# A change to a kernel

A Trainium2 kernel in Tile for eight cores. Each change is traced through the code before it is run; then its result is given, and at the end why.

## The inputs

From the reference program:

~~~python
D_MODEL = 1024
BATCH = 1
SEQ = 256
DEPTH = 2
GRID_W = 64
CTX_LEN = 256
N_MIXERS = 2
N_ATTN_LAYERS = (DEPTH + 1) // 2
N_LRU_LAYERS = DEPTH // 2
HEAD_DIM = 64
N_HEADS = 16
N_KV_HEADS = 4
GROUP = N_HEADS // N_KV_HEADS
WINDOW = 128
ATTN_BLOCK = 128
ROPE_THETA = 10000.0
D_RNN = 1280
LRU_BLOCKS = 16
LRU_BLOCK_W = D_RNN // LRU_BLOCKS
CONV_W = 4
CONV_LEFT = 2
LRU_C = 8.0
N_EXPERTS = 64
TOP_K = 8
N_GROUPS = 8
TOPK_GROUPS = 4
D_EXPERT = 256
ROUTED_SCALE = 2.5
MOE_BLOCK = 128
RMS_EPS = 1e-6
kernel_name = 'hybrid_swa_sink_rglru_moe_dit'
~~~

The reference program's inputs, by name, type and shape, before any split over the cores:

~~~text
x: bfloat16 [1, 256, 1024]
c: bfloat16 [1, 1024]
ctx: bfloat16 [1, 256, 1024]
c_ctx: bfloat16 [1024]
ada_w: bfloat16 [2, 1024, 6144]
ada_b: bfloat16 [2, 6144]
norm1_g: bfloat16 [2, 1024]
norm2_g: bfloat16 [2, 1024]
attn_w_qkv: bfloat16 [1, 1024, 1536]
attn_w_o: bfloat16 [1, 1024, 1024]
attn_sink: bfloat16 [1, 16]
lru_w_in: bfloat16 [1, 1024, 2560]
lru_conv_w: bfloat16 [1, 4, 1280]
lru_conv_b: bfloat16 [1, 1280]
lru_wa: bfloat16 [1, 2, 16, 80, 80]
lru_ba: bfloat16 [1, 2, 1280]
lru_wx: bfloat16 [1, 2, 16, 80, 80]
lru_bx: bfloat16 [1, 2, 1280]
lru_lam: bfloat16 [1, 2, 1280]
lru_w_out: bfloat16 [1, 1280, 1024]
moe_router_w: bfloat16 [2, 1024, 64]
moe_router_bias: bfloat16 [2, 64]
moe_w_gate: bfloat16 [2, 64, 1024, 256]
moe_w_up: bfloat16 [2, 64, 1024, 256]
moe_w_down: bfloat16 [2, 64, 256, 1024]
shared_w_gate: bfloat16 [2, 1024, 256]
shared_w_up: bfloat16 [2, 1024, 256]
shared_w_down: bfloat16 [2, 256, 1024]
final_g: bfloat16 [1024]
~~~

## The kernel

This version passes the check below. Parts that the changes do not touch are left out, as marked.

~~~python
# ... lines 1 to 3 stand in the diff
BF = mybir.dt.bfloat16
F32 = mybir.dt.float32
I32 = mybir.dt.int32
AF = mybir.ActivationFunctionType
OP = mybir.AluOpType
AX = mybir.AxisListType
ALL = [list(range(8))]
CORES = ("core_a", "core_b", "hbm")
EPS = 1e-6
# ... lines 13 to 15 left out
def input_shard_spec():
    return {
# ... lines 18 to 28 left out
        "lru_lam": (None, None, CORES),
        "lru_w_out": (None, CORES, None),
    }
def _tables():
    inv = np.exp(-np.log(10000.0) * np.arange(16, dtype=np.float32) / 16)
    t = np.arange(256)
    row, col = (t // 64).astype(np.float32), (t % 64).astype(np.float32)
    cs = np.zeros((2, 128, 256), np.float32)
    for p in range(128):
# ... lines 38 to 55 stand in the diff
    cs_np, cm_np = _tables()
    cs_d = nc.inline_tensor(cs_np, name="ropecs")
    cm_d = nc.inline_tensor(cm_np, name="cmats")
    with (
        tc.sbuf_pool(name="sb", bufs=1) as sb,
        tc.sbuf_pool(name="wt", bufs=1) as wt,
        tc.sbuf_pool(name="work", bufs=1) as wk,
        tc.psum_pool(name="psum", bufs=1) as pp,
# ... lines 64 to 125 stand in the diff
            nc.sync.dma_start(out=wo[h][:], in_=ins["attn_w_o"][0].rearrange("(c p) n -> p c n", p=128)[:, 4 * h:4 * h + 4])
        sgu, sdn = [], []
        for l in range(2):
            sdn.append(wt.tile([128, 2, 1024], BF, tag="sdn", bufs=1, name=f"sdn{l}"))
        def load_shared(l):
            sgu.append(wt.tile([128, 8, 512], BF, tag="wgu", bufs=6, name=f"sgu{l}"))
            nc.sync.dma_start(out=sgu[l][:, :, 0:256], in_=ins["shared_w_gate"][l].rearrange("(c p) n -> p c n", p=128))
            nc.sync.dma_start(out=sgu[l][:, :, 256:512], in_=ins["shared_w_up"][l].rearrange("(c p) n -> p c n", p=128))
            nc.sync.dma_start(out=sdn[l][:], in_=ins["shared_w_down"][l].rearrange("(c p) n -> p c n", p=128))
        wgu, wdn, stgs = {}, {}, []
        def stage(l):
            stgs.append((wt.tile([128, 8, 512], BF, tag="wgu", bufs=6, name=f"stgu{l}"), wt.tile([128, 2, 1024], BF, tag="wdn", bufs=8, name=f"stdn{l}")))
# ... lines 138 to 152 left out
        load_ada(1)
        win = wt.tile([128, 8, 2, 160], BF, name="win")
        for g in range(2):
            nc.sync.dma_start(out=win[:, :, g], in_=ins["lru_w_in"][0].rearrange("(c p) n -> p c n", p=128)[:, :, bass.ds(pid * 160 + 1280 * g, 160)])
        wout = wt.tile([80, 2, 1024], BF, name="wout")
        nc.sync.dma_start(out=wout[:], in_=ins["lru_w_out"][0].rearrange("(n c) d -> c n d", c=80))
        load_shared(1)
        for e in range(4):
# ... lines 161 to 185 stand in the diff
        hk = sb.tile([80, 4], F32, name="hk")
        nhk = sb.tile([80, 4], F32, name="nhk")
        nc.vector.tensor_scalar(out=hk[:], in0=kk[:], scalar1=-4.0, scalar2=None, op0=OP.mult)
# ... lines 189 to 211 stand in the diff
            mv = md[:].rearrange("p r (a b) -> p (r a) b", b=2)
            mods.append(mv)
        def gather(dst, src):
            with tc.collective(replica_groups=ALL, shared_outs=[dst[:]], sems=1) as cc:
                (s,) = cc.sems
                inc = cc.remote_dma_broadcast_einops(dst[:], src, remote_sem=s, repeat="R p f -> S p R f")
                cc.wait_inc(s, inc, acquire=[dst[:]])
        def alltoall(dst, src):
            with tc.collective(replica_groups=ALL, shared_outs=[dst[:]], sems=1) as cc:
# ... lines 221 to 235 stand in the diff
                                           in1=colA[:, g0:g0 + 8].unsqueeze(2).to_broadcast([128, 8, 2]), op0=OP.add, op1=OP.mult)
            return A
        def bc(v, nv, n):
            return v.unsqueeze(3).to_broadcast([128, 8, nv, n])
# ... lines 240 to 288 stand in the diff
        nc.scalar.copy(vv[:], pv[:])
# ... lines 290 to 325 stand in the diff
        for m in range(8):
            for r in range(8):
                nc.tensor.matmul(py[:, m, :], wo[r // 4][:, r % 4, 128 * m:128 * m + 128], oR[:, r, :], start=(r == 0), stop=(r == 7))
# ... lines 329 to 357 stand in the diff
                for c in range(8):
                    nc.tensor.matmul(p_[:, j, :], wg[:, c, 128 * j:128 * j + 128], xg(c), start=(c == 0), stop=(c == 7))
            sg_ = wk.tile([128, 2, C], BF, name="sge", bufs=2)
            nc.scalar.activation(sg_[:], p_[:, 0:2, :], AF.Silu)
            act = sb.tile([128, 2, C], BF, tag="acte", bufs=6, name="act" + nm)
            nc.vector.tensor_tensor(out=act[:], in0=sg_[:], in1=p_[:, 2:4, :], op=OP.mult)
            for h in range(2):
                q_ = ps([C, 512], tag="t", bufs=2)
                for j in range(2):
                    nc.tensor.matmul(q_[:], act[:, j, :], wd[:, j, 512 * h:512 * h + 512], start=(j == 0), stop=(j == 1))
                if h == 0:
                    nc.scalar.activation(y[:, 0:512], q_[:], AF.Copy, scale=wcol)
# ... lines 370 to 378 stand in the diff
            xb = sb.tile([128, 8, C], BF, tag="xb", name="xb" + nm)
            for h in range(2):
                p_ = ps([128, 4, C])
                for c in range(4):
                    for t in range(NT):
                        nc.tensor.matmul(p_[:, c, :], hall[:, t, 512 * h + 128 * c:512 * h + 128 * c + 128], Pb[:, t, :], start=(t == 0), stop=(t == NT - 1))
                nc.vector.tensor_copy(out=xb[:, 4 * h:4 * h + 4, :], in_=p_[:])
            pw_ = ps([C, 1], tag="t", bufs=2)
# ... lines 387 to 390 left out
            PTb = sb.tile([C, NT, 128], BF, tag="PTf" if nm[0] == "f" else "PTb", name="PTb" + nm)
            pt_ = ps([C, NT, 128], BF)
            for t in range(NT):
                nc.tensor.transpose(pt_[:, t, :], Pb[:, t, :], idb)
            nc.vector.tensor_copy(out=PTb[:], in_=pt_[:])
            yb_ = sb.tile([C, 1024], BF, tag="ybf" if nm[0] == "f" else "yb9", name="yb" + nm)
            swiglu_block(lambda c: xb[:, c, :], stg[0], stg[1], C, wb[:], nm, yb_)
            return yb_, PTb
        def moe(l, x_in, nv, T):
# ... lines 400 to 410 stand in the diff
                for c in range(4):
                    nc.tensor.transpose(pt_[:, c, :], hb16[:, 4 * i + c, :], idb)
                (nc.vector.tensor_copy if i else nc.scalar.copy)(out=hn[:, 512 * i:512 * i + 512], in_=pt_[:].rearrange("t c p -> t (c p)"))
            hall = sb.tile([128, NT, 1024], BF, tag="hT", name=f"hall{l}")
            with tc.collective(replica_groups=ALL, shared_outs=[hall[:]], sems=1) as cc:
                (s,) = cc.sems
# ... lines 417 to 427 stand in the diff
            se = wk.tile([T, 64], F32, name=f"se{l}")
            nc.vector.tensor_tensor(out=se[:], in0=sco[:], in1=rbias[0:T, l, :], op=OP.add)
            g8 = wk.tile([T, 8, 8], F32, name=f"g8{l}")
            for g in range(8):
                nc.vector.max(out=g8[:, g, :], in_=se[:, 8 * g:8 * g + 8])
            gsc = wk.tile([T, 3, 8], F32, name=f"gsc{l}")
            nc.vector.tensor_tensor(out=gsc[:, 0, :], in0=g8[:, :, 0], in1=g8[:, :, 1], op=OP.add)
# ... lines 435 to 446 left out
            with tc.collective(replica_groups=ALL, shared_outs=[wr[:]], sems=1) as cc:
                (s,) = cc.sems
                inc = cc.remote_dma_broadcast_einops(wr[:], wn[:], remote_sem=s, rearrange="R (t p) (S e) -> S (R p) t e", sizes={"p": 16, "e": 8})
# ... lines 450 to 452 left out
            pq = ps([128, NT + 1, 8])
# ... lines 454 to 461 left out
            P = sb.tile([128, NT, 8, C], BF, tag="X", name=f"P{l}")
            PT = sb.tile([C, 8, NT, 128], BF, tag="xn", name=f"PT{l}")
            for e in range(8):
                for t in range(NT):
                    (nc.vector if (e + t) % 4 else nc.gpsimd).tensor_scalar(out=P[:, t, e, :], in0=iota1[:, 0:C], scalar1=pos[:, t, e:e + 1], scalar2=None, op0=OP.is_equal)
            pg = ps([128, 4, T])
            for j in range(4):
                for c in range(8):
                    nc.tensor.matmul(pg[:, j, :], sgu[l][:, c, 128 * j:128 * j + 128], hb16[:, c, :], start=(c == 0), stop=(c == 7))
            sg = wk.tile([128, 2, T], F32, name=f"sg{l}")
# ... lines 472 to 483 stand in the diff
            r1 = wk.tile([128, 4], F32, name=f"r1{l}")
            ri = sb.tile([128, 2], I32, name=f"ri{l}")
            hot = wk.tile([128, 8], F32, name=f"hot{l}")
            nc.vector.scalar_tensor_tensor(out=rem[:], in0=cnt[:], scalar=8.0, in1=iota8[:], op0=OP.mult, op1=OP.add)
            nc.vector.tensor_reduce(out=r1[:, 0:1], in_=rem[:], op=OP.max, axis=AX.X)
            nc.vector.tensor_scalar(out=hot[:], in0=rem[:], scalar1=r1[:, 0:1], scalar2=None, op0=OP.is_equal)
            nc.vector.scalar_tensor_tensor(out=rem[:], in0=hot[:], scalar=-float(C) if EXTRA[l] else 0.0, in1=cnt[:], op0=OP.mult, op1=OP.add)
            nc.vector.tensor_reduce(out=r1[:, 1:2], in_=rem[:], op=OP.max, axis=AX.X)
            nc.vector.tensor_scalar(out=ri[:, 0:1], in0=r1[:, 1:2], scalar1=float(C), scalar2=None, op0=OP.is_gt)
            stg = stgs[l]
            if EXTRA[l]:
# ... lines 495 to 505 left out
                nc.vector.tensor_reduce(out=w9[:], in_=wh[:], op=OP.max, axis=AX.X)
            wsl = wk.tile([C, 8], F32, name=f"wsl{l}")
            ys = []
            for g in range(2):
                xg = sb.tile([128, 8, 4, C], BF, tag="xg", bufs=2, name=f"xg{l}{g}")
                for c in range(8):
                    p_ = ps([128, 4, C])
# ... lines 513 to 525 stand in the diff
                yg = sb.tile([C, 4, 1024], BF, tag="xg", bufs=2, name=f"yg{l}{g}")
                for e in range(4):
                    swiglu_block(lambda c: xg[:, c, e, :], wgu[l, 4 * g + e], wdn[l, 4 * g + e], C, wsl[:, 4 * g + e:4 * g + e + 1], f"{l}_{4 * g + e}", yg[:, e])
                    ys.append((yg[:, e], PT[:, 4 * g + e]))
# ... lines 530 to 536 stand in the diff
            nc.gpsimd.memset(fx[:], 0.0)
            flag = nc.values_load(ri[0:1, 0:1], min_val=0, max_val=1)
            with tc.If(flag > 0):
                posf = wk.tile([128, NT, 8], F32, name=f"posf{l}")
                wrf = wk.tile([128, NT, 8], BF, name=f"wrf{l}")
                nc.vector.tensor_copy(out=wrf[:], in_=wr[:])
                if EXTRA[l]:
                    nc.vector.tensor_scalar(out=posf[:], in0=pos[:], scalar1=float(2 * C), scalar2=10000.0, op0=OP.is_le, op1=OP.mult)
# ... lines 545 to 548 left out
                for w in range(1, -(-N // C)):
                    with tc.For_i(0, 8, 1) as i:
                        pw1 = wk.tile([128, NT], F32, name=f"pw1{l}")
                        nc.vector.tensor_scalar(out=pw1[:], in0=posf[:, :, bass.ds(i, 1)].rearrange("p t o -> p (t o)"), scalar1=-float(C * w), scalar2=None, op0=OP.add)
                        ww1 = wk.tile([128, NT], BF, name=f"ww1{l}")
                        nc.vector.tensor_copy(out=ww1[:], in_=wrf[:, :, bass.ds(i, 1)].rearrange("p t o -> p (t o)"))
                        yf, PTf = one_block(l, i, pw1, ww1, iota1[:, 0:C], hall, NT, C, stg, f"f{l}")
                        for m in range(8):
# ... lines 557 to 563 stand in the diff
                snd, rcv = snd2[:, half], rcv2[:, half]
                for mm in range(4):
                    m = 4 * half + mm
                    p_ = ps([128, NT, 8, 16])
                    for i, (y, pt_) in enumerate(ys):
                        nc.tensor.matmul(p_[:], y[:, 128 * m:128 * m + 128], pt_, start=(i == 0), stop=(i == len(ys) - 1))
                    nc.vector.tensor_tensor(out=snd[:, :, mm, :].rearrange("p s (t q) -> p t s q", q=16), in0=p_[:],
# ... lines 571 to 579 stand in the diff
            load_gu(1, e)
# ... lines 581 to 591 stand in the diff
        gel = sb.tile([80, 2, 256], F32, name="gel")
        uf = sb.tile([80, 2, 2, 256], F32, name="uf", tag="fx")
        ub = sb.tile([80, 2, 512], BF, name="ub", tag="hn")
        for n in range(2):
            pg = ps([80, 8, 32])
            for c in range(8):
                nc.tensor.matmul(pg[:], win[:, c, 0, 80 * n:80 * n + 80], hv[:, c, :, 0:32], start=(c == 0), stop=(c == 7))
            pu = ps([80, 2, 256], tag="s", bufs=2)
# ... lines 600 to 616 left out
        hs = {}
        tra = sb.tile([80, 4, 512], F32, tag="xg", bufs=2, name="tra")
        tia = sb.tile([80, 4, 512], F32, tag="xg", bufs=2, name="tia")
# ... lines 620 to 623 left out
        for n in range(2):
            uff = uf[:, n].rearrange("p s t -> p (s t)")
            for d in range(2):
                i4 = 2 * d + n
                pr = ps([80, 512], tag="t", bufs=2)
# ... lines 629 to 643 left out
        for n, d, aa, ti, vv_ in parts:
# ... lines 645 to 647 left out
            hh = hhf[:, i4, :]
# ... lines 649 to 660 left out
        for m in range(8):
            p_ = ps([128, 8, 32])
# ... lines 663 to 665 left out
        yrcv = sb.tile([128, 8, 256], BF, name="yrcv", tag="hT")
        alltoall(yrcv, ysnd[:].rearrange("p s m t -> p s (m t)"))
        py2 = ps([128, 8, 32])
        for r in range(8):
# ... lines 670 to 678 stand in the diff
        on = sb.tile([32, 1024], BF, name="on")
        nc.vector.tensor_copy(out=on[:], in_=pt[:].rearrange("p c t -> p (c t)"))
        for h in range(2):
            og = sb.tile([32, 8, 512], BF, name=f"og{h}", tag="X" if h else "xn")
            gather(og, on[:, 512 * h:512 * h + 512])
            nc.sync.dma_start(out=outs[0][0].rearrange("(r p) d -> p r d", p=32)[:, :, 512 * h:512 * h + 512], in_=og[:])
~~~

## The check

Each version is built for the chip and then run in the instruction-level simulator with its race detector on. The run must end, and the outputs must be finite and agree with the reference within bounds. A version can fail by a data race, a semaphore race, a deadlock, NaN or inf, wrong values, a read of memory that it has not written, or a refusal by the build. The simulator fills memory that was never written with NaN and refuses most reads of bytes that still belong to an earlier tile. Tile gives a tile its slot at its first write; tiles of one tag take their slots in the order in which the code first writes them, while other ready work may be reordered; a deadlock over slots is found when the kernel is built.

## Change 1, to the kernel above

~~~diff
--- before.py
+++ after.py
@@ -1,3 +1,4 @@
+import ml_dtypes
 import numpy as np
 import concourse.bass as bass
 from concourse import mybir
@@ -38,18 +39,12 @@
         d = p % 64
         ang = (row if d < 32 else col) * inv[d % 16]
         cs[0, p], cs[1, p] = np.cos(ang), np.sin(ang)
-    rot = np.zeros((128, 128), np.float32)
-    for m in range(128):
-        if m % 32 < 16:
-            rot[m + 16, m] = -1.0
-        else:
-            rot[m - 16, m] = 1.0
     i = np.arange(128)
     msk = np.zeros((128, 256), np.float32)
     msk[:, 0:128] = np.where(i[None, :] <= i[:, None], 0.0, -BIG)
     msk[:, 128:256] = np.where(i[None, :] >= i[:, None], 0.0, -BIG)
     tri = (i[:, None] <= i[None, :]).astype(np.float32)
-    return cs, np.concatenate([np.eye(128, dtype=np.float32), rot, msk, tri], axis=1)
+    return cs, np.concatenate([np.eye(128, dtype=np.float32), msk, tri], axis=1).astype(ml_dtypes.bfloat16)
 def kernel(tc, ins, outs):
     nc = tc.nc
     pid = nc.partition_id()
@@ -64,62 +59,59 @@
     ):
         def ps(shape, dt=F32, tag="m", bufs=3):
             return pp.tile(shape, dt, tag=tag, bufs=bufs, name="ps_" + tag)
-        cmf = sb.tile([128, 640], F32, name="cmf", tag="fx")
-        nc.scalar.dma_start(out=cmf[:], in_=cm_d[:, :])
-        rowsA = sb.tile([128, 128], BF, name="rowsA")
-        nc.vector.memset(rowsA[:], 0.0)
-        nc.sync.dma_start(out=rowsA[0:8, :], in_=ins["c"][0, :].rearrange("(c p) -> c p", p=128))
-        nc.sync.dma_start(out=rowsA[8:16, :], in_=ins["c_ctx"][:].rearrange("(c p) -> c p", p=128))
-        ada = []
-        for l in range(2):
-            ada.append([])
+        cmb = sb.tile([128, 2, 8], BF, name="cmb")
+        nc.sync.dma_start(out=cmb[:, 0], in_=ins["c"][0, :].rearrange("(p c) -> p c", c=8))
+        nc.scalar.dma_start(out=cmb[:, 1], in_=ins["c_ctx"][:].rearrange("(p c) -> p c", c=8))
+        cm = sb.tile([128, 512], BF, name="cm")
+        nc.scalar.dma_start(out=cm[:], in_=cm_d[:, :])
+        ada = [[], []]
         def load_ada(l):
             for h in range(2):
                 t = wt.tile([128, 4, 768], BF, tag="wgu", bufs=6, name=f"ada{l}{h}")
-                nc.sync.dma_start(out=t[:], in_=ins["ada_w"][l].rearrange("(c p) n -> p c n", p=128)[:, 4 * h:4 * h + 4])
+                nc.sync.dma_start(out=t[:], in_=ins["ada_w"][l].rearrange("(p c) n -> p c n", c=8)[:, 4 * h:4 * h + 4])
                 ada[l].append(t)
-        load_ada(0)
-        for l in range(2):
-            nc.scalar.dma_start(out=rowsA[16 + 6 * l:22 + 6 * l, :], in_=ins["ada_b"][l].rearrange("(c p) -> c p", p=128))
-            nc.scalar.dma_start(out=rowsA[28 + 8 * l:36 + 8 * l, :], in_=ins["norm1_g"][l].rearrange("(c p) -> c p", p=128))
-            nc.scalar.dma_start(out=rowsA[44 + 8 * l:52 + 8 * l, :], in_=ins["norm2_g"][l].rearrange("(c p) -> c p", p=128))
-        nc.scalar.dma_start(out=rowsA[60:68, :], in_=ins["final_g"][:].rearrange("(c p) -> c p", p=128))
         X = sb.tile([128, 4, 1024], BF, name="X", tag="X")
         nc.sync.dma_start(out=X[:, 0:2], in_=ins["x"][0].rearrange("(i p) d -> p i d", p=128))
+        load_ada(0)
+        adab = sb.tile([1, 2, 768], BF, name="adab", tag="yb9")
+        nc.scalar.dma_start(out=adab[:], in_=ins["ada_b"][:, :].rearrange("(o l) n -> o l n", o=1))
+        rowsA = sb.tile([64, 128], BF, name="rowsA")
+        nc.vector.memset(rowsA[:], 0.0)
+        nc.scalar.dma_start(out=rowsA[0:16, :], in_=ins["norm1_g"][:, :].rearrange("l (c p) -> (l c) p", p=128))
+        nc.scalar.dma_start(out=rowsA[16:32, :], in_=ins["norm2_g"][:, :].rearrange("l (c p) -> (l c) p", p=128))
+        nc.scalar.dma_start(out=rowsA[32:40, :], in_=ins["final_g"][:].rearrange("(c p) -> c p", p=128))
         nc.sync.dma_start(out=X[:, 2:4], in_=ins["ctx"][0].rearrange("(i p) d -> p i d", p=128))
+        wqkv = ins["attn_w_qkv"][0].rearrange("(c p) n -> p c n", p=128)
+        wq = sb.tile([128, 2, 8, 128], BF, name="wq", tag="xg", bufs=2)
+        wk2 = sb.tile([128, 2, 8, 128], BF, name="wk2", tag="xg", bufs=2)
+        wv = sb.tile([128, 8, 64], BF, name="wv", tag="PTb")
+        kvh = pid // 2
+        nc.sync.dma_start(out=wq[:, 0], in_=wqkv[:, :, bass.ds(pid * 128, 128)])
+        nc.sync.dma_start(out=wk2[:, 0, :, 0:64], in_=wqkv[:, :, bass.ds(kvh * 64 + 1024, 64)])
+        nc.sync.dma_start(out=wv[:], in_=wqkv[:, :, bass.ds(kvh * 64 + 1280, 64)])
         xo = sb.tile([64, 1024], BF, name="xo", tag="on")
         nc.sync.dma_start(out=xo[0:32, :], in_=ins["x"][0, bass.ds(pid * 32, 32), :])
         nc.sync.dma_start(out=xo[32:64, :], in_=ins["ctx"][0, bass.ds(pid * 32, 32), :])
-        wqkv = ins["attn_w_qkv"][0].rearrange("(c p) n -> p c n", p=128)
-        wq = sb.tile([128, 8, 128], BF, name="wq", tag="yb9")
-        wkk = sb.tile([128, 8, 128], BF, name="wkk", tag="xb")
-        wv = sb.tile([128, 8, 64], BF, name="wv", tag="PTb")
-        kvh = pid // 2
-        nc.sync.dma_start(out=wq[:], in_=wqkv[:, :, bass.ds(pid * 128, 128)])
-        nc.sync.dma_start(out=wkk[:, :, 0:64], in_=wqkv[:, :, bass.ds(kvh * 64 + 1024, 64)])
-        nc.sync.dma_start(out=wkk[:, :, 64:128], in_=wqkv[:, :, bass.ds(kvh * 64 + 1024, 64)])
-        nc.sync.dma_start(out=wv[:], in_=wqkv[:, :, bass.ds(kvh * 64 + 1280, 64)])
         cs = sb.tile([128, 2, 256], F32, name="cs", tag="gel")
-        nc.scalar.dma_start(out=cs[:], in_=cs_d.rearrange("a p t -> p a t"))
-        sink = sb.tile([128, 2], BF, name="sink")
-        nc.scalar.dma_start(out=sink[:], in_=ins["attn_sink"][0:1, bass.ds(pid * 2, 2)].to_broadcast([128, 2]))
-        rbias = sb.tile([64, 2, 64], BF, name="rbias")
-        for l in range(2):
-            nc.scalar.dma_start(out=rbias[:, l, :], in_=ins["moe_router_bias"][l:l + 1, :].to_broadcast([64, 64]))
-        rw = sb.tile([128, 2, 8, 64], BF, name="rw")
-        for l in range(2):
-            nc.scalar.dma_start(out=rw[:, l], in_=ins["moe_router_w"][l].rearrange("(c p) n -> p c n", p=128))
+        nc.sync.dma_start(out=cs[:], in_=cs_d.rearrange("a p t -> p a t"))
         rowsB = sb.tile([32, 80], BF, name="rowsB")
         nc.vector.memset(rowsB[:], 0.0)
-        nc.scalar.dma_start(out=rowsB[0:8, :], in_=ins["lru_conv_w"][0].rearrange("j (n c) -> (j n) c", c=80))
-        nc.scalar.dma_start(out=rowsB[8:10, :], in_=ins["lru_conv_b"][0].rearrange("(n c) -> n c", c=80))
-        nc.scalar.dma_start(out=rowsB[10:14, :], in_=ins["lru_ba"][0].rearrange("d (n c) -> (d n) c", c=80))
-        nc.scalar.dma_start(out=rowsB[14:18, :], in_=ins["lru_bx"][0].rearrange("d (n c) -> (d n) c", c=80))
-        nc.scalar.dma_start(out=rowsB[18:22, :], in_=ins["lru_lam"][0].rearrange("d (n c) -> (d n) c", c=80))
+        nc.gpsimd.dma_start(out=rowsB[18:22, :], in_=ins["lru_lam"][0].rearrange("d (n c) -> (d n) c", c=80))
+        nc.gpsimd.dma_start(out=rowsB[0:8, :], in_=ins["lru_conv_w"][0].rearrange("j (n c) -> (j n) c", c=80))
+        nc.gpsimd.dma_start(out=rowsB[8:10, :], in_=ins["lru_conv_b"][0].rearrange("(n c) -> n c", c=80))
+        nc.gpsimd.dma_start(out=rowsB[10:14, :], in_=ins["lru_ba"][0].rearrange("d (n c) -> (d n) c", c=80))
+        nc.gpsimd.dma_start(out=rowsB[14:18, :], in_=ins["lru_bx"][0].rearrange("d (n c) -> (d n) c", c=80))
+        sink = sb.tile([128, 2], BF, name="sink")
+        nc.gpsimd.dma_start(out=sink[:], in_=ins["attn_sink"][0:1, bass.ds(pid * 2, 2)].to_broadcast([128, 2]))
+        rbias = sb.tile([64, 2, 64], BF, name="rbias")
+        nc.gpsimd.dma_start(out=rbias[:], in_=ins["moe_router_bias"][:, :].unsqueeze(0).to_broadcast([64, 2, 64]))
+        rwb = sb.tile([128, 2, 8, 64], BF, name="rwb", tag="xb")
+        for l in range(2):
+            nc.gpsimd.dma_start(out=rwb[:, l], in_=ins["moe_router_w"][l].rearrange("(c p) n -> p c n", p=128))
         wgate = sb.tile([80, 2, 2, 2, 80], BF, name="wgate")
         for d in range(2):
-            nc.scalar.dma_start(out=wgate[:, 0, d], in_=ins["lru_wa"][0, d].rearrange("n c e -> c n e"))
-            nc.scalar.dma_start(out=wgate[:, 1, d], in_=ins["lru_wx"][0, d].rearrange("n c e -> c n e"))
+            nc.gpsimd.dma_start(out=wgate[:, 0, d], in_=ins["lru_wa"][0, d].rearrange("n c e -> c n e"))
+            nc.gpsimd.dma_start(out=wgate[:, 1, d], in_=ins["lru_wx"][0, d].rearrange("n c e -> c n e"))
         wo = []
         for h in range(2):
             wo.append(wt.tile([128, 4, 1024], BF, tag="wgu", bufs=6, name=f"wo{h}"))
@@ -161,25 +153,37 @@
             load_gu(1, e)
         for e in range(6):
             load_dn(1, e)
-        cm = sb.tile([128, 640], BF, name="cm")
-        nc.vector.tensor_copy(out=cm[:], in_=cmf[:])
-        idb, rot, msk, tri = cm[:, 0:128], cm[:, 128:256], cm[:, 256:512], cm[:, 512:640]
+        idb, msk, tri = cm[:, 0:128], cm[:, 128:384], cm[:, 384:512]
         ones = sb.tile([128, 128], BF, name="ones")
         nc.vector.memset(ones[:], 1.0)
+        b4 = sb.tile([1, 4], BF, name="b4")
+        nc.vector.memset(b4[:], 0.0)
+        nc.vector.memset(b4[:, 0:2], 1.0)
         iota1 = sb.tile([128, 256], BF, name="iota1")
         nc.gpsimd.iota(iota1[:], [[1, 256]], base=1, channel_multiplier=0, allow_small_or_imprecise_dtypes=True)
         iota8 = sb.tile([128, 8], F32, name="iota8")
         nc.gpsimd.iota(iota8[:], [[1, 8]], base=0, channel_multiplier=0, allow_small_or_imprecise_dtypes=True)
-        sinkf = sb.tile([128, 2], F32, name="sinkf")
-        nc.vector.tensor_copy(out=sinkf[:], in_=sink[:])
-        pA = ps([128, 128], BF)
-        nc.tensor.transpose(pA[:], rowsA[:], idb)
-        colA = sb.tile([128, 68], F32, name="colA")
-        nc.vector.tensor_copy(out=colA[:], in_=pA[:, 0:68])
+        th = sb.tile([128, 2, 8], F32, name="th")
+        nc.scalar.activation(th[:], cmb[:], AF.Tanh, scale=0.5)
+        sc = sb.tile([128, 2, 8], F32, name="sc")
+        nc.vector.scalar_tensor_tensor(out=sc[:], in0=th[:], scalar=1.0, in1=cmb[:], op0=OP.add, op1=OP.mult)
+        nc.vector.tensor_scalar(out=sc[:], in0=sc[:], scalar1=0.5, scalar2=None, op0=OP.mult)
+        s4 = sb.tile([128, 8, 4], BF, name="s4")
+        scv = sc[:].rearrange("p v c -> p c v")
+        nc.vector.tensor_copy(out=s4[:, :, 0:2], in_=scv)
+        nc.vector.tensor_tensor(out=s4[:, :, 2:4], in0=scv, in1=s4[:, :, 0:2], op=OP.subtract)
         pB = ps([80, 32], BF)
         nc.tensor.transpose(pB[:], rowsB[:], idb[0:32, 0:32])
         colB = sb.tile([80, 22], F32, name="colB")
         nc.vector.tensor_copy(out=colB[:], in_=pB[:, 0:22])
+        pA = ps([128, 64], BF)
+        nc.tensor.transpose(pA[:], rowsA[:], idb[0:64, 0:64])
+        colA = sb.tile([128, 40], F32, name="colA")
+        nc.vector.tensor_scalar(out=colA[:], in0=pA[:, 0:40], scalar1=32.0, scalar2=None, op0=OP.mult)
+        sinkf = sb.tile([128, 2], F32, name="sinkf")
+        nc.vector.tensor_copy(out=sinkf[:], in_=sink[:])
+        rw = sb.tile([128, 2, 8, 64], F32, name="rw")
+        nc.gpsimd.tensor_copy(out=rw[:], in_=rwb[:])
         kk = sb.tile([80, 4], F32, name="kk")
         nc.scalar.activation(kk[:], colB[:, 18:22], AF.Exp, scale=-1.0)
         nc.scalar.activation(kk[:], kk[:], AF.Ln, bias=1.0)
@@ -189,23 +193,15 @@
         nc.vector.tensor_scalar(out=nhk[:], in0=kk[:], scalar1=4.0, scalar2=None, op0=OP.mult)
         hb = sb.tile([80, 8], F32, name="hb")
         nc.vector.tensor_scalar(out=hb[:], in0=colB[:, 10:18], scalar1=0.5, scalar2=None, op0=OP.mult)
-        th = sb.tile([128, 16], F32, name="th")
-        nc.scalar.activation(th[:], colA[:, 0:16], AF.Tanh, scale=0.5)
-        sc = sb.tile([128, 16], F32, name="sc")
-        nc.vector.scalar_tensor_tensor(out=sc[:], in0=th[:], scalar=1.0, in1=colA[:, 0:16], op0=OP.add, op1=OP.mult)
-        nc.vector.tensor_scalar(out=sc[:], in0=sc[:], scalar1=0.5, scalar2=None, op0=OP.mult)
-        s4 = sb.tile([128, 8, 4], BF, name="s4")
-        scv = sc[:].rearrange("p (v c) -> p c v", v=2)
-        nc.vector.tensor_copy(out=s4[:, :, 0:2], in_=scv)
-        nc.vector.tensor_tensor(out=s4[:, :, 2:4], in0=scv, in1=s4[:, :, 0:2], op=OP.subtract)
         mods = []
         def ada_layer(l):
             pm = ps([128, 6, 4])
             for j in range(6):
                 for c in range(8):
-                    nc.tensor.matmul(pm[:, j, :], ada[l][c // 4][:, c % 4, 128 * j:128 * j + 128], s4[:, c, :], start=(c == 0), stop=(c == 7))
+                    nc.tensor.matmul(pm[:, j, :], ada[l][c // 4][:, c % 4, 128 * j:128 * j + 128], s4[:, c, :], start=(c == 0), stop=False)
+                nc.tensor.matmul(pm[:, j, :], adab[:, l, 128 * j:128 * j + 128], b4[:], start=False, stop=True)
             ml = sb.tile([128, 6, 2], F32, name=f"ml{l}")
-            nc.vector.tensor_tensor(out=ml[:], in0=pm[:, :, 0:2], in1=colA[:, 16 + 6 * l:22 + 6 * l].unsqueeze(2).to_broadcast([128, 6, 2]), op=OP.add)
+            nc.vector.tensor_copy(out=ml[:], in_=pm[:, :, 0:2])
             nc.vector.tensor_tensor(out=ml[:], in0=pm[:, :, 2:4], in1=ml[:], op=OP.add)
             md = sb.tile([128, 8, 12], F32, name=f"mod{l}")
             gather(md, ml[:].rearrange("p a b -> p (a b)"))
@@ -221,15 +217,6 @@
                 (s,) = cc.sems
                 inc = cc.remote_dma_broadcast_einops(dst[:], src, remote_sem=s, rearrange="R p S f -> S p R f")
                 cc.wait_inc(s, inc, acquire=[dst[:]])
-        def rsqrt(out, ms, shape, nm):
-            y = wk.tile(shape, F32, name=nm + "y")
-            t = wk.tile(shape, F32, name=nm + "t")
-            nc.vector.tensor_scalar(out=t[:].bitcast(I32), in0=ms.bitcast(I32), scalar1=1, scalar2=None, op0=OP.logical_shift_right)
-            nc.vector.tensor_scalar(out=y[:].bitcast(I32), in0=t[:].bitcast(I32), scalar1=-1.0, scalar2=float(0x5F3759DF), op0=OP.mult, op1=OP.add)
-            for it in range(3):
-                nc.vector.scalar_tensor_tensor(out=t[:], in0=y[:], scalar=-0.5, in1=y[:], op0=OP.mult, op1=OP.mult)
-                nc.vector.tensor_tensor(out=t[:], in0=t[:], in1=ms, op=OP.mult)
-                nc.vector.scalar_tensor_tensor(out=out if it == 2 else y[:], in0=t[:], scalar=1.5, in1=y[:], op0=OP.add, op1=OP.mult)
         def amul(l, g0, s0, nm):
             A = sb.tile([128, 8, 2], F32, name=nm)
             nc.vector.scalar_tensor_tensor(out=A[:], in0=mods[l][:, 8 * s0:8 * s0 + 8, :], scalar=1.0,
@@ -240,49 +227,55 @@
         ada_layer(0)
         ss = sb.tile([128, 4], F32, name="ss")
         xn = sb.tile([128, 4, 1024], BF, name="xn", tag="xn")
+        xT = sb.tile([128, 8, 512], BF, name="xT", tag="fx")
+        rs0 = sb.tile([128, 4], F32, name="rs0")
         for i in range(4):
             nc.scalar.activation(xn[:, i], X[:, i], AF.Square, accum_out=ss[:, i:i + 1])
-        nc.vector.tensor_scalar(out=ss[:], in0=ss[:], scalar1=1.0 / 1024, scalar2=EPS, op0=OP.mult, op1=OP.add)
-        rs0 = sb.tile([128, 4], F32, name="rs0")
-        rsqrt(rs0[:], ss[:], [128, 4], "r0")
-        for i in range(4):
+            nc.gpsimd.tensor_scalar(out=rs0[:, i:i + 1], in0=ss[:, i:i + 1], scalar1=1024.0 * EPS, scalar2=-0.5, op0=OP.add, op1=OP.pow)
             nc.vector.tensor_scalar(out=xn[:, i], in0=X[:, i], scalar1=rs0[:, i:i + 1], scalar2=None, op0=OP.mult)
-        A1 = amul(0, 28, 1, "A1_0")
-        hT = sb.tile([128, 8, 512], BF, tag="hT", name="hT")
-        for i in range(4):
             pt = ps([128, 8, 128], BF, tag="t", bufs=2)
-            v = 0 if i < 2 else 1
             for c in range(8):
                 nc.tensor.transpose(pt[:, c, :], xn[:, i, 128 * c:128 * c + 128], idb)
+            (nc.scalar.copy if i % 2 else nc.vector.tensor_copy)(out=xT[:, :, 128 * i:128 * i + 128], in_=pt[:])
+        xr = sb.tile([128, 8, 64], F32, name="xr", tag="xa")
+        pt = ps([128, 8, 64], BF, tag="t", bufs=2)
+        for c in range(8):
+            nc.tensor.transpose(pt[:, c, :], xo[:, 128 * c:128 * c + 128], idb[0:64, 0:64])
+        nc.vector.tensor_copy(out=xr[:], in_=pt[:])
+        nc.gpsimd.tensor_copy(out=wk2[:, 0, :, 64:128], in_=wk2[:, 0, :, 0:64])
+        for w in (wk2, wq):
+            wa = w[:, 0].rearrange("p c (b h k) -> p c b h k", h=2, k=16)
+            wb_ = w[:, 1].rearrange("p c (b h k) -> p c b h k", h=2, k=16)
+            nc.gpsimd.tensor_scalar(out=wb_[:, :, :, 0, :], in0=wa[:, :, :, 1, :], scalar1=-1.0, scalar2=None, op0=OP.mult)
+            nc.gpsimd.tensor_copy(out=wb_[:, :, :, 1, :], in_=wa[:, :, :, 0, :])
+        A1 = amul(0, 0, 1, "A1_0")
+        hT = sb.tile([128, 8, 512], BF, tag="hT", name="hT")
+        for c in range(8):
+            for v in range(2):
+                dst, src = hT[:, c, 256 * v:256 * v + 256], xT[:, c, 256 * v:256 * v + 256]
+                if c % 3 == 2:
+                    nc.scalar.activation(dst, src, AF.Identity, scale=A1[:, c, v:v + 1], bias=mods[0][:, c, v:v + 1])
+                else:
+                    nc.vector.tensor_scalar(out=dst, in0=src, scalar1=A1[:, c, v:v + 1], scalar2=mods[0][:, c, v:v + 1], op0=OP.mult, op1=OP.add)
+        qk = []
+        for nm, w, tg in (("q", wq, "m"), ("k", wk2, "s")):
+            pq = ps([128, 512], tag=tg, bufs=3 if tg == "m" else 2)
+            pr = ps([128, 256], tag=tg, bufs=3 if tg == "m" else 2)
             for c in range(8):
-                dst = hT[:, c, 128 * i:128 * i + 128]
-                if c % 2 == 0:
-                    nc.vector.tensor_scalar(out=dst, in0=pt[:, c, :], scalar1=A1[:, c, v:v + 1], scalar2=mods[0][:, c, v:v + 1], op0=OP.mult, op1=OP.add)
-                else:
-                    nc.scalar.activation(dst, pt[:, c, :], AF.Identity, scale=A1[:, c, v:v + 1], bias=mods[0][:, c, v:v + 1])
-        xr = sb.tile([128, 8, 64], F32, name="xr", tag="xa")
-        pt = ps([128, 8, 128], BF, tag="t", bufs=2)
-        for c in range(8):
-            nc.tensor.transpose(pt[:, c, 0:64], xo[:, 128 * c:128 * c + 128], idb[0:64, 0:64])
-        nc.vector.tensor_copy(out=xr[:], in_=pt[:, :, 0:64])
-        qk = []
-        for nm, w in (("q", wq), ("k", wkk)):
-            pq = ps([128, 512])
+                nc.tensor.matmul(pq[:], w[:, 0, c, :], hT[:, c, :], start=(c == 0), stop=(c == 7))
             for c in range(8):
-                nc.tensor.matmul(pq[:], w[:, c, :], hT[:, c, :], start=(c == 0), stop=(c == 7))
+                nc.tensor.matmul(pr[:], w[:, 1, c, :], hT[:, c, 0:256], start=(c == 0), stop=(c == 7))
             raw = sb.tile([128, 512], BF, name=nm + "raw", tag="Pb" if nm == "q" else "hn")
-            nc.scalar.copy(raw[:], pq[:])
-            pr = ps([128, 256])
-            nc.tensor.matmul(pr[:], rot, raw[:, 0:256], start=True, stop=True)
             t1 = wk.tile([128, 256], F32, name="rp1")
             t2 = wk.tile([128, 256], F32, name="rp2")
+            nc.scalar.copy(raw[:, 256:512], pq[:, 256:512])
             nc.vector.tensor_tensor(out=t1[:], in0=pq[:, 0:256], in1=cs[:, 0, :], op=OP.mult)
             nc.vector.tensor_tensor(out=t2[:], in0=pr[:], in1=cs[:, 1, :], op=OP.mult)
             nc.vector.tensor_tensor(out=raw[:, 0:256], in0=t1[:], in1=t2[:], op=OP.add)
             qk.append(raw)
         qT, kT = qk
         vv = sb.tile([128, 4, 64], BF, name="vv")
-        pv = ps([128, 4, 64])
+        pv = ps([128, 4, 64], tag="t", bufs=2)
         for i in range(4):
             for c in range(8):
                 nc.tensor.matmul(pv[:, i, :], hT[:, c, 128 * i:128 * i + 128], wv[:, c, :], start=(c == 0), stop=(c == 7))
@@ -290,36 +283,46 @@
         oT = sb.tile([128, 8, 64], BF, name="oT", tag="oT")
         for hh in range(2):
             hs = slice(64 * hh, 64 * hh + 64)
+            st = wk.tile([128, 4, 4], F32, name="st", bufs=2)
+            Pa = wk.tile([128, 1536], BF, name="P", bufs=2)
+            Sc = ps([128, 2, 256])
+            S4, P4 = [], []
             for u in range(4):
-                isx = u < 2
-                k0, nk = (0, 512) if isx else (256, 256)
-                S = ps([128, 512], tag="s", bufs=2)
-                nc.tensor.matmul(S[:, 0:nk], qT[hs, 128 * u:128 * u + 128], kT[hs, k0:k0 + nk], start=True, stop=not isx)
-                if isx:
+                if u < 2:
+                    S = ps([128, 512], tag="s", bufs=2)[:]
+                    P4.append(Pa[:, 512 * u:512 * u + 512])
+                else:
+                    S = Sc[:, u - 2]
+                    P4.append(Pa[:, 512 + 256 * u:768 + 256 * u])
+                k0, nk = (0, 512) if u < 2 else (256, 256)
+                nc.tensor.matmul(S, qT[hs, 128 * u:128 * u + 128], kT[hs, k0:k0 + nk], start=True, stop=u >= 2)
+                if u < 2:
                     mc = 128 if u == 0 else 0
                     nc.tensor.matmul(S[:, mc:mc + 128], idb, msk[:, 128 * u:128 * u + 128], start=False, stop=True)
-                st = wk.tile([128, 4], F32, name="st", bufs=3)
-                P = wk.tile([128, 512], BF, name="P", bufs=2)
-                nc.vector.reduce_max(out=st[:, 0:1], in_=S[:, 0:nk], axis=AX.X)
-                nc.vector.tensor_scalar(out=st[:, 0:1], in0=st[:, 0:1], scalar1=0.125, scalar2=sinkf[:, hh:hh + 1], op0=OP.mult, op1=OP.max)
-                nc.vector.tensor_scalar(out=st[:, 1:2], in0=st[:, 0:1], scalar1=-1.0, scalar2=None, op0=OP.mult)
-                nc.scalar.activation(P[:, 0:nk], S[:, 0:nk], AF.Exp, scale=0.125, bias=st[:, 1:2], accum_out=st[:, 2:3])
-                nc.scalar.activation(st[:, 3:4], st[:, 1:2], AF.Exp, bias=sinkf[:, hh:hh + 1])
-                nc.vector.tensor_tensor(out=st[:, 2:3], in0=st[:, 2:3], in1=st[:, 3:4], op=OP.add)
-                nc.vector.reciprocal(out=st[:, 2:3], in_=st[:, 2:3])
-                nc.vector.tensor_scalar(out=P[:, 0:nk], in0=P[:, 0:nk], scalar1=st[:, 2:3], scalar2=None, op0=OP.mult)
+                nc.vector.reduce_max(out=st[:, 0, u:u + 1], in_=S, axis=AX.X)
+                S4.append(S)
+            nc.vector.tensor_scalar(out=st[:, 0], in0=st[:, 0], scalar1=0.125, scalar2=sinkf[:, hh:hh + 1], op0=OP.mult, op1=OP.max)
+            nc.vector.tensor_scalar(out=st[:, 1], in0=st[:, 0], scalar1=-1.0, scalar2=None, op0=OP.mult)
+            for u in range(4):
+                nc.scalar.activation(P4[u], S4[u], AF.Exp, scale=0.125, bias=st[:, 1, u:u + 1], accum_out=st[:, 2, u:u + 1])
+            nc.scalar.activation(st[:, 3], st[:, 1], AF.Exp, bias=sinkf[:, hh:hh + 1])
+            nc.vector.tensor_tensor(out=st[:, 2], in0=st[:, 2], in1=st[:, 3], op=OP.add)
+            nc.vector.reciprocal(out=st[:, 2], in_=st[:, 2])
+            for u in range(4):
+                k0, nk = (0, 512) if u < 2 else (256, 256)
+                n = nk // 128
+                P = P4[u]
+                nc.vector.tensor_scalar(out=P, in0=P, scalar1=st[:, 2, u:u + 1], scalar2=None, op0=OP.mult)
                 pt = ps([128, 4, 128], BF, tag="t", bufs=2)
-                n = nk // 128
                 for kc in range(n):
                     nc.tensor.transpose(pt[:, kc, :], P[:, 128 * kc:128 * kc + 128], idb)
-                PT = wk.tile([128, 4, 128], BF, name="PT", bufs=2)
-                nc.scalar.copy(PT[:, 0:n], pt[:, 0:n])
+                PT = wk.tile([128, 4, 128], BF, name="PT", bufs=3)
+                (nc.vector.tensor_copy if u % 2 else nc.scalar.copy)(out=PT[:, 0:n], in_=pt[:, 0:n])
                 po = ps([128, 128])
                 for kc in range(n):
                     nc.tensor.matmul(po[hs, :], vv[:, k0 // 128 + kc, :], PT[:, kc, :], start=(kc == 0), stop=(kc == n - 1))
-                ub = u % 2
-                o0 = 0 if isx else 32
-                nc.vector.tensor_copy(out=oT[hs, 4 * ub:4 * ub + 4, o0:o0 + 32], in_=po[hs, :].rearrange("p (a b) -> p a b", b=32))
+                o0 = 0 if u < 2 else 32
+                (nc.scalar.copy if u % 2 else nc.vector.tensor_copy)(out=oT[hs, 4 * (u % 2):4 * (u % 2) + 4, o0:o0 + 32], in_=po[hs, :].rearrange("p (a b) -> p a b", b=32))
         oR = sb.tile([128, 8, 64], BF, name="oR")
         alltoall(oR, oT[:])
         py = ps([128, 8, 64])
@@ -329,29 +332,32 @@
         def resid(x_in, y, l, gs, nv, T, nm):
             n = T // nv
             t = wk.tile([128, 8, T], F32, tag="rt", name="rt" + str(T))
-            nc.vector.tensor_tensor(out=t[:].rearrange("p c (v n) -> p c v n", v=nv), in0=y.rearrange("p c (v n) -> p c v n", v=nv),
-                                    in1=bc(mods[l][:, 8 * gs:8 * gs + 8, 0:nv], nv, n), op=OP.mult)
             o = sb.tile([128, 8, T], F32, name=nm, tag="xa" if nm[:4] == "xmoe" else "x1")
-            nc.vector.tensor_tensor(out=o[:], in0=t[:], in1=x_in, op=OP.add)
+            for h in range(2):
+                c4 = slice(4 * h, 4 * h + 4)
+                nc.vector.tensor_tensor(out=t[:, c4].rearrange("p c (v n) -> p c v n", v=nv), in0=y[:, c4].rearrange("p c (v n) -> p c v n", v=nv),
+                                        in1=mods[l][:, 8 * gs + 4 * h:8 * gs + 4 * h + 4, 0:nv].unsqueeze(3).to_broadcast([128, 4, nv, n]), op=OP.mult)
+                nc.vector.tensor_tensor(out=o[:, c4], in0=t[:, c4], in1=x_in[:, c4], op=OP.add)
             return o
-        def rms(x, T, nm):
+        def norm(x, A, sh, nv, T, out):
+            n = T // nv
             sq = wk.tile([128, 8, T], BF, tag="sq", name="sq" + str(T))
-            nc.vector.tensor_tensor(out=sq[:], in0=x, in1=x, op=OP.mult)
             pm = ps([128, T])
-            for c in range(8):
-                nc.tensor.matmul(pm[:], ones[:], sq[:, c, :], start=(c == 0), stop=(c == 7))
-            ms = wk.tile([128, T], F32, name="ms" + str(T))
-            nc.vector.tensor_scalar(out=ms[:], in0=pm[:], scalar1=1.0 / 1024, scalar2=EPS, op0=OP.mult, op1=OP.add)
-            r = wk.tile([128, T], F32, name="rr" + str(T))
-            rsqrt(r[:], ms[:], [128, T], "rq" + str(T))
-            o = sb.tile([128, 8, T], F32, tag="rms", name=nm)
-            nc.vector.tensor_tensor(out=o[:], in0=x, in1=r[:].unsqueeze(1).to_broadcast([128, 8, T]), op=OP.mult)
-            return o
-        def modulate(h, A, sh, nv, T):
-            n = T // nv
-            v = h[:].rearrange("p c (v n) -> p c v n", v=nv)
-            nc.vector.tensor_tensor(out=v, in0=v, in1=bc(A, nv, n), op=OP.mult)
-            nc.vector.tensor_tensor(out=v, in0=v, in1=bc(sh, nv, n), op=OP.add)
+            for h in range(2):
+                nc.scalar.activation(sq[:, 4 * h:4 * h + 4], x[:, 4 * h:4 * h + 4], AF.Square)
+                for c in range(4 * h, 4 * h + 4):
+                    nc.tensor.matmul(pm[:], ones[:], sq[:, c, :], start=(c == 0), stop=(c == 7))
+            xA = wk.tile([128, 8, T], F32, tag="rt", name="xA" + str(T))
+            nc.vector.tensor_tensor(out=xA[:].rearrange("p c (v n) -> p c v n", v=nv), in0=x.rearrange("p c (v n) -> p c v n", v=nv), in1=bc(A, nv, n), op=OP.mult)
+            r_ = wk.tile([128, T], F32, tag="rr", name="rr" + str(T))
+            nc.vector.tensor_scalar(out=r_[:], in0=pm[:], scalar1=1024.0 * EPS, scalar2=None, op0=OP.add)
+            nc.gpsimd.tensor_scalar(out=r_[:], in0=r_[:], scalar1=-0.5, scalar2=None, op0=OP.pow)
+            rb = r_[:].unsqueeze(1).to_broadcast([128, 8, T])
+            if sh is None:
+                nc.vector.tensor_tensor(out=out, in0=xA[:], in1=rb, op=OP.mult)
+                return
+            nc.vector.tensor_tensor(out=xA[:], in0=xA[:], in1=rb, op=OP.mult)
+            nc.vector.tensor_tensor(out=out.rearrange("p c (v n) -> p c v n", v=nv), in0=xA[:].rearrange("p c (v n) -> p c v n", v=nv), in1=bc(sh, nv, n), op=OP.add)
         def swiglu_block(xg, wg, wd, C, wcol, nm, y):
             p_ = ps([128, 4, C], tag="s", bufs=2)
             for j in range(4):
@@ -370,9 +376,9 @@
                 else:
                     nc.vector.tensor_scalar(out=y[:, 512:1024], in0=q_[:], scalar1=wcol, scalar2=None, op0=OP.mult)
         def one_block(l, e, pos, wcol, iot, hall, NT, C, stg, nm):
-            nc.sync.dma_start(out=stg[0][:, :, 0:256], in_=ins["moe_w_gate"][l, bass.ds(e, 1)].rearrange("o (c p) n -> p (o c) n", p=128))
-            nc.sync.dma_start(out=stg[0][:, :, 256:512], in_=ins["moe_w_up"][l, bass.ds(e, 1)].rearrange("o (c p) n -> p (o c) n", p=128))
-            nc.sync.dma_start(out=stg[1][:], in_=ins["moe_w_down"][l, bass.ds(e, 1)].rearrange("o (c p) n -> p (o c) n", p=128))
+            nc.gpsimd.dma_start(out=stg[0][:, :, 0:256], in_=ins["moe_w_gate"][l, bass.ds(e, 1)].rearrange("o (c p) n -> p (o c) n", p=128))
+            nc.gpsimd.dma_start(out=stg[0][:, :, 256:512], in_=ins["moe_w_up"][l, bass.ds(e, 1)].rearrange("o (c p) n -> p (o c) n", p=128))
+            nc.gpsimd.dma_start(out=stg[1][:], in_=ins["moe_w_down"][l, bass.ds(e, 1)].rearrange("o (c p) n -> p (o c) n", p=128))
             Pb = sb.tile([128, NT, C], BF, tag="Pb", name="Pb" + nm)
             for t in range(NT):
                 nc.vector.tensor_scalar(out=Pb[:, t, :], in0=iot, scalar1=pos[:, t:t + 1], scalar2=None, op0=OP.is_equal)
@@ -400,11 +406,11 @@
             N = 8 * T
             NT = N // 128
             C = CAP[l]
-            A2 = amul(l, 44 + 8 * l, 4, f"A2_{l}")
-            h = rms(x_in, T, f"h2_{l}")
-            modulate(h, A2[:, :, 0:nv], mods[l][:, 24:32, 0:nv], nv, T)
+            A2 = amul(l, 16 + 8 * l, 4, f"A2_{l}")
+            h = sb.tile([128, 8, T], F32, tag="rms", name=f"h2_{l}")
+            norm(x_in, A2[:, :, 0:nv], mods[l][:, 24:32, 0:nv], nv, T, h[:])
             hb16 = sb.tile([128, 8, T], BF, name=f"h2b{l}", tag="h2b0")
-            nc.vector.tensor_copy(out=hb16[:], in_=h[:])
+            nc.scalar.copy(hb16[:], h[:])
             hn = sb.tile([T, 1024], BF, name=f"hn{l}", tag="hn")
             for i in range(2):
                 pt_ = ps([T, 4, 128], BF, tag="t", bufs=2)
@@ -417,11 +423,8 @@
                 inc = cc.remote_dma_broadcast_einops(hall[:], hn[:], remote_sem=s, repeat="R (t p) f -> S (R p) t f", sizes={"p": 16})
                 cc.wait_inc(s, inc, acquire=[hall[:]])
             pl = ps([T, 64])
-            hlo = wk.tile([128, 8, T], BF, name="hlo")
-            nc.vector.tensor_tensor(out=hlo[:], in0=h[:], in1=hb16[:], op=OP.subtract)
-            for i, hx in enumerate((hb16, hlo)):
-                for c in range(8):
-                    nc.tensor.matmul(pl[:], hx[:, c, :], rw[:, l, c, :], start=(i + c == 0), stop=(i == 1 and c == 7))
+            for c in range(8):
+                nc.tensor.matmul(pl[:], h[:, c, :], rw[:, l, c, :], start=(c == 0), stop=(c == 7))
             sco = wk.tile([T, 64], F32, name=f"sco{l}")
             nc.scalar.activation(sco[:], pl[:], AF.Tanh, scale=0.5)
             nc.vector.tensor_scalar(out=sco[:], in0=sco[:], scalar1=0.5, scalar2=0.5, op0=OP.mult, op1=OP.add)
@@ -472,12 +475,10 @@
             nc.scalar.activation(sg[:], pg[:, 0:2, :], AF.Silu)
             sact = wk.tile([128, 2, T], BF, name=f"sact{l}")
             nc.vector.tensor_tensor(out=sact[:], in0=sg[:], in1=pg[:, 2:4, :], op=OP.mult)
-            pd = ps([128, 8, T])
+            pf = pp.tile([128, 8, T], F32, tag="f", bufs=1, name=f"pf{l}")
             for m in range(8):
                 for c in range(2):
-                    nc.tensor.matmul(pd[:, m, :], sdn[l][:, c, 128 * m:128 * m + 128], sact[:, c, :], start=(c == 0), stop=(c == 1))
-            fsh = sb.tile([128, 8, T], F32, name=f"fsh{l}", tag="fsh")
-            nc.vector.tensor_copy(out=fsh[:], in_=pd[:])
+                    nc.tensor.matmul(pf[:, m, :], sdn[l][:, c, 128 * m:128 * m + 128], sact[:, c, :], start=(c == 0), stop=False)
             cnt = wk.tile([128, 8], F32, name=f"cnt{l}")
             nc.vector.tensor_copy(out=cnt[:], in_=pq[:, NT, :])
             rem = wk.tile([128, 8], F32, name=f"rem{l}")
@@ -513,13 +514,13 @@
                     for t in range(NT):
                         nc.tensor.matmul(p_[:], hall[:, t, 128 * c:128 * c + 128], P[:, t, 4 * g:4 * g + 4, :], start=(t == 0), stop=(t == NT - 1))
                     (nc.vector.tensor_copy if c % 2 else nc.scalar.copy)(out=xg[:, c], in_=p_[:])
-                pw_ = ps([C, 4], tag="f", bufs=1)
+                pw_ = ps([C, 4])
                 for e in range(4):
                     for t in range(NT):
                         nc.tensor.matmul(pw_[:, e:e + 1], P[:, t, 4 * g + e, :], wr[:, t, 4 * g + e:4 * g + e + 1], start=(t == 0), stop=(t == NT - 1))
                 nc.vector.tensor_copy(out=wsl[:, 4 * g:4 * g + 4], in_=pw_[:])
                 for e in range(4):
-                    pt_ = ps([C, NT, 128], BF, tag="f", bufs=1)
+                    pt_ = ps([C, NT, 128], BF)
                     for t in range(NT):
                         nc.tensor.transpose(pt_[:, t, :], P[:, t, 4 * g + e, :], idb)
                     nc.any.tensor_copy(out=PT[:, 4 * g + e], in_=pt_[:])
@@ -530,7 +531,7 @@
             if l == 0:
                 ada_layer(1)
             if EXTRA[l]:
-                er = nc.values_load(ri[0:1, 1:2], engines=[mybir.EngineType.SP], min_val=0, max_val=7)
+                er = nc.values_load(ri[0:1, 1:2], engines=[mybir.EngineType.Pool], min_val=0, max_val=7)
                 y9, PT9 = one_block(l, er, pos9, w9, iota1[:, C:2 * C], hall, NT, C, stg, f"9{l}")
                 ys.append((y9[:], PT9[:]))
             fx = sb.tile([128, 8, N], BF, tag="fx", name=f"fx{l}")
@@ -557,7 +558,6 @@
                             p_ = ps([128, N])
                             nc.tensor.matmul(p_[:], yf[:, 128 * m:128 * m + 128], PTf[:].rearrange("s t k -> s (t k)"), start=True, stop=True)
                             nc.vector.tensor_tensor(out=fx[:, m, :], in0=fx[:, m, :], in1=p_[:], op=OP.add)
-            pf = pp.tile([128, 8, T], F32, tag="f", bufs=1, name=f"pf{l}")
             snd2 = sb.tile([128, 2, 8, 4, T], BF, name=f"snd{l}", tag="X")
             rcv2 = sb.tile([128, 2, 8, 4 * T], BF, name=f"rcv{l}", tag="hT")
             for half in range(2):
@@ -571,9 +571,8 @@
                                             in1=fx[:, m, :].rearrange("p (t s q) -> p t s q", t=NT, s=8), op=OP.add)
                 alltoall(rcv, snd.rearrange("p s m t -> p s (m t)"))
                 for r in range(8):
-                    nc.tensor.matmul(pf[:, 4 * half:4 * half + 4, :].rearrange("p m t -> p (m t)"), idb, rcv[:, r, :], start=(r == 0), stop=(r == 7))
-            nc.vector.tensor_tensor(out=fsh[:], in0=fsh[:], in1=pf[:], op=OP.add)
-            return resid(x_in, fsh[:], l, 5, nv, T, f"xmoe{l}")
+                    nc.tensor.matmul(pf[:, 4 * half:4 * half + 4, :].rearrange("p m t -> p (m t)"), idb, rcv[:, r, :], start=False, stop=(r == 7))
+            return resid(x_in, pf[:], l, 5, nv, T, f"xmoe{l}")
         x1 = resid(xr[:], py[:], 0, 2, 2, 64, "x1")
         x2 = moe(0, x1[:], 2, 64)
         for e in range(4, 8):
@@ -581,11 +580,9 @@
         for e in range(6, 8):
             load_dn(1, e)
         stage(1)
-        A1b = amul(1, 36, 1, "A1_1")
-        h = rms(x2[:], 64, "h1_1")
-        modulate(h, A1b[:], mods[1][:, 0:8, :], 2, 64)
+        A1b = amul(1, 8, 1, "A1_1")
         hb16 = sb.tile([128, 8, 64], BF, name="h1b", tag="h2b0")
-        nc.vector.tensor_copy(out=hb16[:], in_=h[:])
+        norm(x2[:], A1b[:], mods[1][:, 0:8, :], 2, 64, hb16[:])
         hall = sb.tile([128, 8, 512], BF, tag="hT", name="hall_l")
         gather(hall, hb16[:].rearrange("p c t -> p (c t)"))
         hv = hall[:].rearrange("p r (c t) -> p c r t", t=64)
@@ -670,9 +667,8 @@
             nc.tensor.matmul(py2[:].rearrange("p m t -> p (m t)"), idb, yrcv[:, r, :], start=(r == 0), stop=(r == 7))
         x3 = resid(x2[:, :, 0:32], py2[:], 1, 2, 1, 32, "x3")
         x4 = moe(1, x3[:], 1, 32)
-        fo = rms(x4[:], 32, "fo")
         fb = sb.tile([128, 8, 32], BF, name="fb")
-        nc.vector.tensor_tensor(out=fb[:], in0=fo[:], in1=colA[:, 60:68].unsqueeze(2).to_broadcast([128, 8, 32]), op=OP.mult)
+        norm(x4[:], colA[:, 32:40].unsqueeze(2), None, 1, 32, fb[:])
         pt = ps([32, 8, 128], BF, tag="t", bufs=2)
         for c in range(8):
             nc.tensor.transpose(pt[:, c, :], fb[:, c, :], idb)
~~~

### Trace

1. Hunks in order.
   - Constants: `rot` dropped; `cm` is `[128, 512]` BF, loaded by DMA from an `ml_dtypes.bfloat16` table.
   - Loads: `cmb`, `adab` (tag "yb9"), a 64-row `rowsA`, `wq`/`wk2` (tag "xg", bufs 2), `rwb` (tag "xb"); small loads move to `nc.gpsimd`.
   - Setup: `b4`, `th`/`sc`/`s4` built from `cmb`, `colA` `[128, 40]` times 32, `rw` in F32.
   - `ada_layer`: bias through a K=1 matmul.
   - `rsqrt` removed; `OP.pow` on GpSimd.
   - Layer-0 norm: `xT` (tag "fx"), rotated weights in `w[:, 1]`, PSUM tags "m", "s" and "t".
   - Attention: `Pa`, `st` `[128, 4, 4]`, `Sc` (tag "m").
   - `resid` in halves; `rms` and `modulate` merged into `norm`.
   - `one_block`: DMAs on GpSimd, `er` on Pool.
   - `moe`: F32 router; `pd`, `fsh` and the late `pf` replaced by an early `pf` (tag "f", bufs 1); `pw_` and `pt_` move to tag "m".
   - Tail: `norm` for layer 1 and the final output.

2. Conditioning order. `cmb` uses `"(p c) -> p c"` with c=8, and `ada_w` uses `"(p c) n -> p c n"` with c=8. At p=3, c=5 both name row 29. `s4[:, c, :]` meets `ada[l][c // 4][:, c % 4]`, which is chunk c. The contraction sum is unchanged.

3. Ada bias. `b4` is zeroed and then `[:, 0:2]` is set to 1, giving 1,1,0,0. For each j, eight matmuls run with `start=(c == 0)`, then `adab[:, l, 128 * j:...]` `[1, 128]` against `b4` `[1, 4]` with start=False. Within one j no other start intervenes, so the bias adds into columns 0 and 1, and `md` takes high plus low parts. At j=1 the start clears bits over the bank, but j=0 receives nothing afterwards; its data stays. Is `adab` alive for layer 1? `ada_layer(1)` precedes the `one_block` call that makes `yb9`, so the last reader comes first. Closed.

4. Norm scale. `colA` is 32·g. `rs0` is (sum + 1024·EPS)^-0.5, and 32 times that equals (mean + EPS)^-0.5. `A1` carries the 32. The column offsets 0, 8, 16 + 8l and 32:40 match `rowsA` rows 0:16, 16:32 and 32:40. GpSimd's operands in the two pow instructions are `ss`/`rs0` and `r_`, all SBUF; the PSUM read of `pm` is done by `nc.vector`. The Trainium skill does not list pow for this engine, so a small build doubt remains.

5. Rotation. The old matrix gave -q[m+16] for m%32<16, else q[m-16]. The new writes put `-wa[..., 1, :]` in half 0 and `wa[..., 0, :]` in half 1 of each 32. For m=5: -column 21; for m=20: column 4. These agree. The key copy `wk2[:, 0, :, 64:128]` is written before `wa` is read, and Tile tracks that dependency.

6. Attention. `Pa` ranges are 0:512, 512:1024, 1024:1280 and 1280:1536, disjoint. The two "s" slots hold u=0 and 1 until their Exp; `Sc` holds one "m" slot, leaving two of three for `po`. Could hh=1 stall for ever? In `Sc`, u=3's start clears bits of u=2, whose single matmul is already complete, and ScalarE and VectorE read data, not bits. Closed.

7. PSUM slots: m 3 + t 2 + s 2 + f 1 = 8 banks. `pf` F32 `[128, 8, 64]` is 512 words, 2048 bytes, exactly one bank; at T=32 it is 1024 bytes of one bank. It now lives from the shared expert to the final `resid`. The printed users of "f" in between moved to "m". Some `moe` lines are left out, so a further user of "f" there cannot be checked. Layer 1's `pf` waits only on layer 0's `resid`, which is earlier. `resid` reads `pf` with `mods` in SBUF, one PSUM input per instruction.

8. Accumulation in `pf`. First part, layer 0:
   `nc.tensor.matmul(pf[:, m, :], ..., start=(c == 0), stop=False)`.
   - m=0: c=0 starts and writes words 0:64; c=1 adds and the bits of 0:64 are set.
   - m=1: c=0 starts again, in the same bank and all four quadrants. The Trainium skill's PSUM page says such a start clears the written bits of the whole 2 KiB bank, not only the output's words, and leaves the data. Bits 0:64 are now clear; 64:128 are set.
   - m=4: after its two matmuls only 256:320 is set.
   - m=7: after its two matmuls only 448:512 is set.
   The data in all 512 words is right at this point; the bits cover only m=7.

9. Second part: `nc.tensor.matmul(pf[:, 4 * half:4 * half + 4, :]..., idb, rcv[:, r, :], start=False, stop=(r == 7))`.
   - half=0, r=0: words 0:256, all bits clear. A matmul without start overwrites where the bit is clear. The shared-expert values for m=0..3 are replaced by `rcv[:, 0]`, and the bits become set.
   - r=1..7: they add, so m=0..3 end as the routed sum alone.
   - half=1, r=0: words 256:448 are clear and overwritten; 448:512 is set and adds.
   So the shared output is lost for m=0..6 and kept only for m=7. Does anything else restore the bits? Matmuls printed in between go to other tiles in other banks, and engine writes do not change the bits. Does anything re-add the shared part? `fsh` and its add are gone, and `resid(x_in, pf[:], ...)` reads `pf` alone. Could the routed matmuls run before m=7's start? They write the same tile after it in code, and the page says matmuls complete in program order. The old code was safe because `pd` was copied to `fsh` before any later accumulation and the late `pf` had its own start per half.

10. Layer 1: 256 words in one bank, the same pattern; m=7's words 224:256 alone keep their bits. So 7/8 of the shared expert's output vanishes in both layers. The values are finite, since the overwrites use real `rcv` data.

11. Other places. The router's F32 operands `h` and `rw` share a dtype, and `rw` is written from `rwb` before use; `rwb` is read before `xb` tiles reuse its tag. `er` on Pool matches the GpSimd-issued DMAs that use it. `norm`'s `pm` starts at c=0 and stops at c=7 with no other start in its tile. `xA` takes tag "rt" after `resid`'s `t` is consumed. These hold.

12. The pow operand and unseen "f" users are only possibilities at build. The forecast is a finished run with finite, wrong outputs.

Verdict before the run: it gives wrong values (chance of passing: 10 in 100).

### Result

The version was refused by the build.

~~~text
AssertionError: tensor_scalar on nc.gpsimd: op0=add and op1=pow must each be one of bypass, add, subtract, mult, max, min, is_equal, is_gt, is_ge, is_le, is_lt, the Pool engine's TENSOR_SCALAR op set (neuron-cc: NCC_IXCG966 "Instruction engine check failed (Pool)"; a bit-vector op pair is a Vector-engine-only form there, NCC_IBIR766). not_equal and the bit-vector ops run on nc.vector.tensor_scalar; divide, pow, mod and abs_max on neither engine's tensor_scalar
~~~

## Why change 1 failed

Another version passed the same check. Against the failing version (the hunks that bear on the fault; 2 others are left out):

~~~diff
--- before.py
+++ after.py
@@ -156,6 +156,10 @@
         idb, msk, tri = cm[:, 0:128], cm[:, 128:384], cm[:, 384:512]
         ones = sb.tile([128, 128], BF, name="ones")
         nc.vector.memset(ones[:], 1.0)
+        mhalf = sb.tile([128, 64], F32, name="mhalf")
+        nc.vector.memset(mhalf[:], -0.5)
+        zrow = sb.tile([1, 512], BF, name="zrow")
+        nc.vector.memset(zrow[:], 0.0)
         b4 = sb.tile([1, 4], BF, name="b4")
         nc.vector.memset(b4[:], 0.0)
         nc.vector.memset(b4[:, 0:2], 1.0)
@@ -231,7 +235,8 @@
         rs0 = sb.tile([128, 4], F32, name="rs0")
         for i in range(4):
             nc.scalar.activation(xn[:, i], X[:, i], AF.Square, accum_out=ss[:, i:i + 1])
-            nc.gpsimd.tensor_scalar(out=rs0[:, i:i + 1], in0=ss[:, i:i + 1], scalar1=1024.0 * EPS, scalar2=-0.5, op0=OP.add, op1=OP.pow)
+            nc.vector.tensor_scalar(out=ss[:, i:i + 1], in0=ss[:, i:i + 1], scalar1=1024.0 * EPS, scalar2=None, op0=OP.add)
+            nc.gpsimd.tensor_tensor(out=rs0[:, i:i + 1], in0=ss[:, i:i + 1], in1=mhalf[:, 0:1], op=OP.pow)
             nc.vector.tensor_scalar(out=xn[:, i], in0=X[:, i], scalar1=rs0[:, i:i + 1], scalar2=None, op0=OP.mult)
             pt = ps([128, 8, 128], BF, tag="t", bufs=2)
             for c in range(8):
@@ -351,7 +356,7 @@
             nc.vector.tensor_tensor(out=xA[:].rearrange("p c (v n) -> p c v n", v=nv), in0=x.rearrange("p c (v n) -> p c v n", v=nv), in1=bc(A, nv, n), op=OP.mult)
             r_ = wk.tile([128, T], F32, tag="rr", name="rr" + str(T))
             nc.vector.tensor_scalar(out=r_[:], in0=pm[:], scalar1=1024.0 * EPS, scalar2=None, op0=OP.add)
-            nc.gpsimd.tensor_scalar(out=r_[:], in0=r_[:], scalar1=-0.5, scalar2=None, op0=OP.pow)
+            nc.gpsimd.tensor_tensor(out=r_[:], in0=r_[:], in1=mhalf[:, 0:T], op=OP.pow)
             rb = r_[:].unsqueeze(1).to_broadcast([128, 8, T])
             if sh is None:
                 nc.vector.tensor_tensor(out=out, in0=xA[:], in1=rb, op=OP.mult)
~~~

The message names a `tensor_scalar` on `nc.gpsimd` with `op0=add` and `op1=pow`. That is the line change 1 adds in the layer-0 norm loop: `nc.gpsimd.tensor_scalar(out=rs0[:, i:i + 1], in0=ss[:, i:i + 1], scalar1=1024.0 * EPS, scalar2=-0.5, op0=OP.add, op1=OP.pow)`. It is met at i=0, after `ada_layer(0)` and before any `norm` call, so the builder's assertion stops there. The deciding rule comes from the message: the Pool engine's `tensor_scalar` takes a short list of ops without pow, and VectorE's does not take pow either, so changing only the engine would not help.

The second pow, `nc.gpsimd.tensor_scalar(out=r_[:], ..., op0=OP.pow)` in `norm`, falls under the same list; the build never reached it.

The repair adds `mhalf`, filled with -0.5, moves the EPS addition to `nc.vector.tensor_scalar`, and takes the power with `nc.gpsimd.tensor_tensor(..., op=OP.pow)` at both places. This cures the refusal: the arithmetic is the same in a form that the build accepted, and the passing run kept it.

On a chip. The build refuses this version, so no program exists and nothing reaches a chip.

The trace in hindsight. Step 4 named the two pow instructions, checked that their operands lie in SBUF, and left only "a small build doubt". Step 12 then ranked that doubt below a run-time fault, although a refusal precedes any run. The op was never tested against the engine's instruction. The printed lines of the version before show no pow: its `rsqrt` did a bit shift and three Newton rounds on `nc.vector`, so pow on Pool was new. The op list itself is in the message.

Steps 8 to 10 found a second fault: `start=(c == 0)` for each m in one bank, then `start=False` for the routed sum. By the Trainium skill's PSUM page, seven of eight m blocks lose the shared term. No run reached it. The passing version adds a row of zeros, `zrow`, but no printed hunk uses it, so how that version fills `pf` cannot be read here.

To carry over. When a change replaces a computation with a new op on GpSimd, check that op against the instruction's list for that engine before tracing values; a doubt about a build rule outranks a fault that only a run could show.
